# A change to a kernel

A Trainium2 kernel in raw Bass. Each change is traced through the code before it is run; then its result is given, and at the end why.

## The inputs

From the reference program:

~~~python
D_MODEL = 1024
BATCH = 1
SEQ = 256
DEPTH = 1
GDN_HEADS = 8
GDN_HEAD_DIM = 128
GDN_WIDTH = GDN_HEADS * GDN_HEAD_DIM
SSD_HEADS = 16
SSD_HEAD_DIM = 64
SSD_WIDTH = SSD_HEADS * SSD_HEAD_DIM
SSD_GROUPS = 2
SSD_STATE = 128
BC_WIDTH = SSD_GROUPS * SSD_STATE
MIX_WIDTH = GDN_WIDTH + SSD_WIDTH
CONV_K = 7
CHUNK = 64
N_EXPERTS = 16
EXPERT_FF = 512
EC_FACTOR = 2
EPS = 1e-6
DT_MIN = 1e-3
DT_MAX = 0.1
CONV_CH = 3 * GDN_WIDTH + SSD_WIDTH + 2 * BC_WIDTH
GATE_CH = GDN_WIDTH + SSD_WIDTH
SCALAR_CH = 4 * GDN_HEADS + 2 * SSD_HEADS
PROJ_OUT = CONV_CH + GATE_CH + SCALAR_CH
F32 = jnp.float32
DEPTH_2 = 2
BLOCK = 128
NEG = -1e30
MLA_HEADS = 8
MLA_Q_RANK = 256
MLA_KV_RANK = 128
MLA_NOPE = 64
MLA_ROPE = 32
MLA_V = 64
MLA_WIDTH = MLA_HEADS * MLA_V
ROPE_THETA = 10000.0
SWA_HEADS = 8
SWA_KV_HEADS = 2
SWA_GROUP = SWA_HEADS // SWA_KV_HEADS
SWA_HEAD_DIM = 64
SWA_WINDOW = 128
SWA_WIDTH = SWA_HEADS * SWA_HEAD_DIM
SWA_KV_WIDTH = SWA_KV_HEADS * SWA_HEAD_DIM
N_BRANCH = 3
def setup_inputs(seed=0):
    out = dict(first_inputs(seed))
    for name, value in second_inputs(seed + 1).items():
        if name != "x":
            out[name + "_2"] = value
    return out
def setup_inputs(seed=0):
    import zlib
    import numpy as np
    out = dict(_drawn_inputs(seed))
    spreads = {}
    factors = {'conv_b': 3.408,
     'gdn_norm_w': 4.728,
     'ssd_D': 5.606,
     'ssd_norm_w': 3.967,
     'norm2_w': 3.921,
     'b_ada_2': 2.773,
     'g_q_2': 8.0,
     'g_kv_2': 3.103,
     'sink_2': 28.578,
     'lam_k1_2': 8.0,
     'lam_k2_2': 19.842,
     'lam_q2_2': 2.817,
     'g_sub_2': 3.165}
    for name, (base, spread) in spreads.items():
        noise = np.random.default_rng([zlib.crc32(name.encode()), seed]).standard_normal(out[name].shape)
        drawn = base * np.exp(spread * noise) if base else spread * noise
        out[name] = __import__('jax').numpy.asarray(drawn.astype(out[name].dtype))
    for name, factor in factors.items():
        out[name] = (out[name] * factor).astype(out[name].dtype)
    return out
~~~

## The kernel

This version passes the check below. Parts that the changes do not touch are left out, as marked.

~~~python
import math
from contextlib import ExitStack
import concourse.bass as bass
from concourse import mybir
import numpy as np
P = 128
F32 = mybir.dt.float32
F32R = mybir.dt.float32r
ALU = mybir.AluOpType
ACT = mybir.ActivationFunctionType
AX_X = mybir.AxisListType.X
EPS = 1e-6
T = 256
TT = T // P
D = 1024
DK = D // P
GH, GD = 8, 128
# ... lines 18 to 32 left out
L2 = 2
HM, NOPE, ROPE, VM = 8, 64, 32, 64
QK_M = NOPE + ROPE
HS, KVS, DS = 8, 2, 64
HD, DD = 4, 64
# ... lines 38 to 41 left out
BRANCH = 512
RQ, RKV = 256, 128
BIAS_W = 3 * P
# ... lines 45 to 57 left out
MODS = 3 * DK
V_GSUB = V_BADA + L2 * MODS
V_C = V_GSUB + L2
class Steps:
    def __init__(self, sem, names):
        self.sem, self.names, self.n = sem, names.split(), 0
    def at(self, name, r=0):
        return r * len(self.names) + self.names.index(name) + 1
    def one(self, name):
        due = self.names[self.n % len(self.names)]
        assert due == name, (due, name)
        self.n += 1
        return 1
# ... lines 71 to 107 left out
SCALE_M = float(QK_M) ** -0.5
# ... lines 109 to 135 left out
def hybrid_kernel(nc, A, out, scratch):
# ... lines 137 to 142 left out
    with ctx:
        def sem(name):
            return ctx.enter_context(nc.semaphore(name))
# ... lines 146 to 151 left out
        bank = [ctx.enter_context(nc.psum_tensor(f"bank{i}", [P, 512], F32)) for i in range(8)]
# ... lines 153 to 159 left out
        xres = sb("xres", TT, D)
# ... lines 161 to 166 left out
        g_sub = sb("g_sub", L2)
# ... lines 168 to 171 left out
        with ExitStack() as st:
# ... lines 173 to 220 left out
            X, Y = ([four(free, 2048 + 1024 * i + 512 * s) for s in range(2)] for i in range(2))
# ... lines 222 to 233 left out
        g_post = sb("g_post", L2, D, where=post)
        bias = sb("bias", HS + HD, BIAS_W, where=post)
# ... lines 236 to 265 left out
        with ExitStack() as st:
# ... lines 267 to 273 left out
            oa = sb("oa", TT, BRANCH, where=st)
            oT, oT_r = twin("oT", BRANCH // P, T, where=st)
            oT_hi, xT_hi = (st.enter_context(nc.sbuf_tensor(n, [P, k, T], F32R)) for n, k in (("oT_hi", BRANCH // P), ("xT_hi", DK)))
            tmp = sb("tmp", 2, 512, where=st)
# ... lines 278 to 280 left out
            rr = sb("rr", TT, HS, where=st)
            krt = sb("krt", TT, ROPE, where=st)
            stat3 = sb("stat3", 16, where=st)
# ... lines 284 to 350 left out
        front_act = Steps(sem("front_act"), "rms n0 n1 n2 n3 n4 n5 n6 n7 beta eg ed")
# ... lines 352 to 410 left out
        rt_act = Steps(sem("rt_act"), "rms n0 n1 n2 n3 exp affT")
# ... lines 412 to 422 left out
        cmb_act = Steps(sem("cmb_act"), "rms")
# ... lines 424 to 427 left out
        xs_dve, os_dve = Steps(sem("xs_dve"), "x0 x1 x2 x3 y0 y1 y2 y3"), Steps(sem("os_dve"), "bank")
        pj_pe, pj_act = Steps(sem("pj_pe"), "job"), Steps(sem("pj_act"), "job")
        mp_act = Steps(sem("mp_act"), "rms c0 c1")
# ... lines 431 to 433 left out
        un_s, un_T, un_V = (Steps(sem(f"un_{x}"), "unit") for x in ("s", "T", "V"))
        un_max, un_a = Steps(sem("un_max"), "unit"), Steps(sem("un_a"), "unit")
        un_exp, un_pT = Steps(sem("un_exp"), "unit"), Steps(sem("un_pT"), "unit")
        gt_pe, gt_act = Steps(sem("gt_pe"), "group"), Steps(sem("gt_act"), "group")
        to_act, to_dve = Steps(sem("to_act"), "t"), Steps(sem("to_dve"), "ss o")
        ot_pe, ot_act = Steps(sem("ot_pe"), "bank"), Steps(sem("ot_act"), "bank")
# ... lines 440 to 447 stand in the diff
                return v.rearrange("p a n -> p (a n)")
            zb = z[b % 2]
            if b == 0:
                return [[("nat", 0, 512, t, [(cqkv[:, t, :], 0, 416, ACT.Copy, 1.0), (zb[:, t, 0:96], 416, 512, ACT.Silu, 1.0)]),
                         ("nat", 0, 416, t, [(zb[:, t, 96:512], 0, 416, ACT.Silu, 1.0)])] for t in range(TT)]
            if b == 1:
                return [[("T", i * 256, 256, None, [(flat(qbT[:, 2 * i:2 * i + 2, :]), 0, 512, ACT.Copy, DS ** -0.5)])
                         for i in range(2)],
                        [("T", 0, 128, None, [(kbT[:, 0, :], 0, 256, ACT.Copy, 1.0)]),
                         ("both", 0, 256, None, [(vb[:, t, :], 256 * t + 128, 256 * t + 256, ACT.Copy, 1.0) for t in range(TT)])],
                        [("nat", 0, 512, t, [(zb[:, t, :], 0, 512, ACT.Silu, 1.0)]) for t in range(TT)]]
            return [[("T", i * 256, 256, None, [(flat(dst[:, 2 * i:2 * i + 2, :]), 0, 512, ACT.Copy, s)]) for i in range(2)]
                    for dst, s in ((qcT, DD ** -0.5), (kcT, 1.0))] + \
                   [[("nat", 0, 512, t, [(vc[:, t, :], 0, 512, ACT.Copy, 1.0)]) for t in range(TT)]]
# ... lines 462 to 467 left out
        pj_before = [l * (4 + 8 + 6 + 6) for l in range(L2)]
# ... lines 469 to 484 left out
        def _(sp):
            sp.dma_start(xres[:], A["x"][0].rearrange("(t p) d -> p t d", p=P)).then_inc(load_x, 16)
# ... lines 487 to 491 left out
            for dst, name in ((brow, "dtb"), (arow, "alog"), (drow, "ssd_D")):
                lo = 0
                for part in (A[name] if isinstance(A[name], list) else [A[name]]):
                    n = part.shape[-1]
                    sp.dma_start(dst[:, lo:lo + n], part.to_broadcast([P, n])).then_inc(load_small, 16)
# ... lines 497 to 521 left out
        def _(pe):
# ... lines 523 to 548 left out
            def release(ins):
                if pending:
                    ins.then_inc(*pending.pop(0))
# ... lines 552 to 558 left out
            def tr(o, i):
                return release(nc.tensor.transpose(o, i, eye[0:i.shape[0], 0:i.shape[0]]))
# ... lines 561 to 672 left out
            def q4(b, i, n=1):
                return b[:, i * P:(i + n) * P]
# ... lines 675 to 871 left out
            mm(bank[5][0:HS + HD, :], relb[0:BUCKETS, :], rel_c[0:BUCKETS, P:P + 2 * T]).then_inc(pre_pe.sem, pre_pe.one("table"))
# ... lines 873 to 960 left out
            def at(pair, *index):
                return [v[index] for v in pair]
# ... lines 963 to 990 left out
            def normed_transposes(l, t):
                pe.wait_ge(ln_dve.sem, ln_dve.at(f"xn{t}", l))
                for i in range(2):
                    for j in range(4):
                        k = 4 * i + j
                        last = tr(q4(bank[2 * t + i], j), xn3[:, t, k * P:(k + 1) * P])
                    last.then_inc(ln_pe.sem, ln_pe.one(f"x{2 * t + i}"))
# ... lines 998 to 1018 left out
            for l in range(L2):
# ... lines 1020 to 1024 left out
                for b in range(3):
                    n_b = 3 * l + b
                    if b:
                        pe.wait_ge(gt_act.sem, groups(n_b))
                        pe.wait_ge(ot_act.sem, 2 * n_b)
# ... lines 1030 to 1098 left out
                            last.then_inc(tq_pe.sem, tq_pe.one("bank"))
# ... lines 1100 to 1105 left out
                    for it in range(UNITS + 2):
# ... lines 1107 to 1134 left out
                        elif b == 2:
                            t = it - UNITS
# ... lines 1137 to 1143 left out
                        if 1 <= it <= UNITS:
                            u = it - 1
# ... lines 1146 to 1148 left out
                            for j in range(2 if b == 2 else 4):
                                m, kt = j // 2, j % 2
                                last = tr(q4(bank[2 + u % 2], j), prob[:, u % 2, m, kt * P:(kt + 1) * P])
                            last.then_inc(un_T.sem, un_T.one("unit"))
                        if it >= 2:
                            u = it - 2
                            t, i = u // 4, u % 4
                            pe.wait_ge(un_pT.sem, 8 * n_b + u + 1)
                            for m in range(1 if b == 2 else 2):
                                h = 2 * i + m
                                for kt in range(TT):
                                    if b == 0:
                                        v_ = kvm[:, kt, h * P + NOPE:(h + 1) * P]
                                    elif b == 1:
                                        v_ = vb[:, kt, h // 4 * DS:(h // 4 + 1) * DS]
                                    else:
                                        v_ = vc[:, kt, i * P:(i + 1) * P]
# ... lines 1166 to 1173 stand in the diff
                    if b < 2:
                        take_split("w_in_2")
# ... lines 1176 to 1183 stand in the diff
                        last.then_inc(ot_pe.sem, ot_pe.one("bank"))
                    if b < 2:
# ... lines 1186 to 1195 stand in the diff
                            last = mm3(bank[i][:], at(os_, every, k, slice(t * P, (t + 1) * P)), at(ws[half], every, k),
                                       k == 0, k == BRANCH // P - 1)
                        last.then_inc(bo_pe.sem, bo_pe.one("q"))
                        if t:
                            part_read()
                for t in range(TT):
                    pe.wait_ge(bo_dve.sem, 12 * l + 8 + 2 * t + 2)
                    for i in range(2):
                        for j in range(4):
                            k = 4 * i + j
                            last = tr(q4(bank[2 * t + i], j), y[:, t, k * P:(k + 1) * P])
                        last.then_inc(yt_pe.sem, yt_pe.one("bank"))
                pe.wait_ge(gt_act.sem, groups_end(3 * l + 2))
                ws = []
                for t in range(TT):
                    pe.wait_ge(xs_dve.sem, xs_dve.at(f"y{2 * t + 1}", l))
                    for half in range(2):
                        if t == 0:
                            take_split("w_out_2")
# ... lines 1215 to 1228 stand in the diff
            def link(ins):
                n_chain[0] += 1
                ins.then_inc(act_chain, 1)
                act.wait_ge(act_chain, n_chain[0])
            def f(o, i, fn, scale=1.0, bias=0.0, **kw):
                return nc.scalar.activation(o, i, fn, scale=scale, bias=bias, **kw)
            def split_hi(h, most=99):
                for q in range(hi_done.n, min(2 * h + 2, 2 * len(parts_of), hi_done.n + most)):
                    n = parts_of[q // 2][0]
                    raw_, _, hi = piece(q)
                    if q % 2 == 0:
                        act.wait_ge(landed[slot[n]], arrived(n))
                        home, before = hi_home[q // 2]
                        if before is not None:
                            act.wait_ge(hi_read, before + 1)
                        elif home == "q0":
                            act.wait_ge(*block_free(max(m for m in range(n2) if slot[m] == RING - 1)))
                        if plan[n][0] == "w_out_2" and home == "q0":
                            act.wait_ge(un_V.sem, 8 * (3 * plan[n][1] + 3))
                        if home == "g":
                            act.wait_ge(bo_dve.sem, 12 * plan[n][1])
                    f(hi, raw_, ACT.Copy).then_inc(hi_done.sem, hi_done.one("piece"))
            def rms(ssq, r, n):
                return f(r, ssq, ACT.Sqrt, scale=1.0 / n, bias=EPS)
            act.wait_ge(load_x, 16)
            for t in range(TT):
                link(f(xn[:, t, :], xres[:, t, :], ACT.Square, accum_out=small[:, t:t + 1]))
            rms(small[:, 0:2], small[:, 2:4], D).then_inc(front_act.sem, front_act.one("rms"))
            act.wait_ge(front_dve.sem, front_dve.at("cols"))
            for k in range(DK):
                if k % 2 == 0:
                    act.wait_ge(front_pe.sem, front_pe.at(f"x{k // 2}"))
                f(xT[:, k, :], bank[k // 2][:, k % 2 * T:(k % 2 + 1) * T], ACT.Copy, scale=cols[:, V_N1 + k:V_N1 + k + 1]
# ... lines 1262 to 1270 left out
            link(f(sa[:], sa[:], ACT.Exp, scale=-1.0))
            f(sl[:], sa[:], ACT.Ln, bias=1.0).then_inc(front_sl, 1)
# ... lines 1273 to 1278 left out
            def squares(i):
                act.wait_ge(conv_out.sem, 2 * i + 2)
                f(nsq[i], cT[:, 2 * i:2 * i + 2, :].rearrange("p a n -> p (a n)"), ACT.Square).then_inc(norm_sq.sem, 1)
            def inverse_norms(i0):
# ... lines 1283 to 1287 left out
                for i in range(i0, i0 + 4):
                    f(nsq[i], nsq[i], ACT.Exp, scale=-0.5).then_inc(norm_act.sem, 1)
            act.wait_ge(margins, 1)
            for n in range(CT):
# ... lines 1292 to 1299 left out
                f(acc[:, i, :], raw[:, i, 0:T], ACT.Identity, scale=cols[:, V_CW + n:V_CW + n + 1],
                  bias=cols[:, V_CB + n:V_CB + n + 1]).then_inc(conv_tap0.sem, 1)
# ... lines 1302 to 1317 left out
            def nat_copy(i):
# ... lines 1319 to 1324 left out
                f(o, v, ACT.Copy).then_inc(nat_out.sem, 1)
            act.wait_ge(front_dve.sem, front_dve.at("done"))
            for h in range(GH):
# ... lines 1328 to 1330 left out
                for c in range(TT):
                    for d in range(2):
                        i = 2 * c + d
                        last = f(E[h % 2][:, i, :], bank[2 + h % 2][:, i * P:(i + 1) * P], ACT.Exp,
                                 bias=nbias[:, c, d * GH + h:d * GH + h + 1])
# ... lines 1336 to 1344 left out
            for r in range(GH // 2):
# ... lines 1346 to 1348 left out
                def rows_out(n):
                    act.wait_ge(ada_pe.sem, ada_pe.at("rows", n))
                    f(ntmp[:, n % 2, :], bank[6][:], ACT.Copy).then_inc(ada_act.sem, ada_act.one("rows"))
                rows_out(3 * r)
                rows_out(3 * r + 1)
                for s, h, p_, d_, a_, o_ in each():
                    act.wait_ge(p_.sem, p_.at("X5", r))
                    f(X[s], bank[1 + 3 * s][:].rearrange("p (i n) -> p i n", i=4), ACT.Copy).then_inc(a_.sem, a_.one("X5"))
                rows_out(3 * r + 2)
                for s, h, p_, d_, a_, o_ in each():
                    act.wait_ge(p_.sem, p_.at("Y6", r))
                    f(Y[s], bank[2 + 3 * s][:].rearrange("p (i n) -> p i n", i=4), ACT.Copy).then_inc(a_.sem, a_.one("Y6"))
# ... lines 1361 to 1368 left out
                for s, h, p_, d_, a_, o_ in each():
                    act.wait_ge(p_.sem, p_.at("Q2", r))
                    for i, (c, d) in enumerate(((1, 0), (0, 1))):
                        last = f(QS[s][:, c, :], bank[6 + s][:, i * P:(i + 1) * P], ACT.Copy,
                                 scale=eg[:, c, d * GH + h:d * GH + h + 1])
# ... lines 1374 to 1376 left out
            for t in range(TT):
                for h in range(GH):
                    last = f(cT[:, h, t * P:(t + 1) * P], onat[:, t, h * GD:(h + 1) * GD], ACT.Square,
                             accum_out=small[:, 8 + t * GH + h:9 + t * GH + h])
# ... lines 1381 to 1383 left out
            f(r_, r_, ACT.Exp, scale=-0.5).then_inc(mix_act.sem, mix_act.one("gdn"))
            def mix_copy(i):
                act.wait_ge(mixT_pe.sem, i + 1)
                b = bank[i % 4 if i >= 4 else 0]
                if i < 4:
                    f(mixT[:, 2 * i:2 * i + 2, :], b[:].rearrange("p (a n) -> p a n", a=2), ACT.Copy,
                      scale=cols[:, V_GDN:V_GDN + 1]).then_inc(mixT_act.sem, 1)
# ... lines 1391 to 1395 left out
            for u in range(8):
                act.wait_ge(ssd_min_pool.sem, u + 1)
                f(df[u % 2], df[u % 2], ACT.Exp).then_inc(ssd_act.sem, 1)
                if u % 2 == 0:
                    act.wait_ge(ssds_pe.sem, ssds_pe.at("h", u // 2))
                    f(hst[u // 2 % 2], bank[7][:], ACT.Copy).then_inc(ssds_act.sem, 1)
# ... lines 1402 to 1406 left out
            rms(r_, r_, MIX // 2 // SG).then_inc(mix_act.sem, mix_act.one("ssd"))
# ... lines 1408 to 1412 left out
            rms(small[:, 0:2], small[:, 2:4], D).then_inc(rt_act.sem, rt_act.one("rms"))
# ... lines 1414 to 1422 left out
            f(affT[0:NE, :], bank[5][0:NE, 0:T], ACT.Copy).then_inc(rt_act.sem, rt_act.one("affT"))
            for k in range(DK):
                act.wait_ge(gat_pe.sem, k + 1)
                f(xsT[:, k, :], bank[k % 4][:], ACT.Copy, scale=n2_rows[:, k:k + 1]).then_inc(gat_act.sem, 1)
            act.wait_ge(pre_dve.sem, pre_dve.at("lam"))
            f(lsum[:], lsum[:], ACT.Exp).then_inc(pre_act.sem, pre_act.one("lam"))
            def bias_out(h):
                act.wait_ge(pre_pe.sem, pre_pe.at(f"b{h}"))
                f(bias[:, h, :], bank[3 + 3 * (h % 2)][:, 0:BIAS_W], ACT.Copy).then_inc(pre_act.sem, pre_act.one(f"b{h}"))
            for h in range(HS + HD):
                bias_out(h)
            for gi in range(NE // EG):
# ... lines 1435 to 1439 left out
                f(hidT[:, gi % 2, :], bank[2][:], ACT.Copy).then_inc(ex_act.sem, ex_act.one("hT"))
                act.wait_ge(ex_pe.sem, ex_pe.at("y1", gi))
                f(ysb[:, gi, 512:1024], bank[5][:], ACT.Copy).then_inc(ex_act.sem, ex_act.one("y1"))
            split_hi(1)
            for t in range(TT):
                act.wait_ge(cmb_dve.sem, cmb_dve.at(f"h{t}"))
                link(f(xn2[:, t, :], xres[:, t, :], ACT.Square, accum_out=small[:, t:t + 1]))
            rms(small[:, 0:2], small[:, 2:4], D).then_inc(cmb_act.sem, cmb_act.one("rms"))
            read = [0]
            def hi_before(n):
                split_hi(read[0] + n)
                read[0] += n
            def do_job(job):
                act.wait_ge(pj_pe.sem, pj_act.n + 1)
                o = bank_of(pj_act.n)
                for dst, lo, hi, fn, s in job[4]:
                    last = f(dst, o[:, lo:hi], fn, scale=s)
                last.then_inc(pj_act.sem, pj_act.one("job"))
            def ln_squares(l, t):
# ... lines 1459 to 1462 left out
                link(f(xn3[:, t, :], xres[:, t, :], ACT.Square, accum_out=small[:, t:t + 1]))
                rms(small[:, t:t + 1], small[:, 2 + t:3 + t], D).then_inc(ln_rms.sem, ln_rms.one(f"t{t}"))
            def ln_copies(l, t):
                for i in range(2):
                    act.wait_ge(ln_pe.sem, ln_pe.at(f"x{2 * t + i}", l))
                    for j in range(4):
                        k = 4 * i + j
                        last = f(xT[:, k, t * P:(t + 1) * P], bank[2 * t + i][:, j * P:(j + 1) * P], ACT.Identity,
                                 scale=s_col[:, l, k:k + 1], bias=modc[:, l * MODS + k:l * MODS + k + 1])
                    last.then_inc(ln_act.sem, ln_act.one(f"n{2 * t + i}"))
            def latent_squares(t):
                act.wait_ge(pj_act.sem, pj_act.n)
                for i, (lo, n) in enumerate(((0, RQ), (RQ, RKV))):
                    last = f(tmp[:, 0, 0:n], cqkv[:, t, lo:lo + n], ACT.Square, accum_out=stat3[:, 2 * i + t:2 * i + t + 1])
# ... lines 1477 to 1480 left out
            split_hi(3)
            ln_copies(0, 1)
            for l in range(L2):
                for b in range(3):
                    n_b = 3 * l + b
                    if n_b >= 2:
                        act.wait_ge(to_dve.sem, to_dve.at("o", 2 * (n_b - 2) + 1))
                    if b == 0:
                        (first, second), (third, fourth) = proj_jobs(0)
# ... lines 1490 to 1495 stand in the diff
                        rms(stat3[:, 2:4], stat3[:, 6:8], RKV).then_inc(mp_act.sem, mp_act.one("rms"))
                        do_job(fourth)
                        read[0] += 4
                        split_hi(read[0] + 1)
                    for section in proj_jobs(b)[1:] if b else []:
                        for j, job in enumerate(section):
                            if job[0] == "T":
                                hi_before(1)
                            elif job[0] == "nat" and j == 0:
                                hi_before(2)
                            do_job(job)
                        split_hi(read[0] + 1)
                    if b == 0:
                        act.wait_ge(mp_pe.sem, mp_pe.at("c0", l))
                        for i in range(2):
                            v = V_GQ + 2 * l + i
                            last = f(cqT[:, i, :], bank[0][:, i * T:(i + 1) * T], ACT.Copy, scale=cols[:, v:v + 1])
                        last.then_inc(mp_act.sem, mp_act.one("c0"))
                        act.wait_ge(mp_pe.sem, mp_pe.at("c1", l))
                        f(cqT[:, 2, :], bank[1][:, 0:T], ACT.Copy, scale=cols[:, V_GKV + l:V_GKV + l + 1]
                          ).then_inc(mp_act.sem, mp_act.one("c1"))
                        for dst, widths in ((qm, ((0, 512), (512, 256))), (kvm, ((0, 512), (512, 512)))):
                            for t in range(TT):
                                for lo, n in widths:
                                    do_job((0, 0, 0, 0, [(dst[:, t, lo:lo + n], 0, n, ACT.Copy, 1.0)]))
                        for i in range(8):
                            act.wait_ge(tq_pe.sem, 8 * l + i + 1)
                            dst = qmT if i < 4 else kmT
                            f(dst[0:QK_M, 2 * (i % 4):2 * (i % 4) + 2, :], bank[i % 2][0:QK_M, :].rearrange("p (a n) -> p a n", a=2),
                              ACT.Copy).then_inc(tq_act.sem, tq_act.one("bank"))
# ... lines 1526 to 1529 left out
                            f(gs[:, t, 0:512], bank[2 + t][:], ACT.Sigmoid).then_inc(gt_act.sem, gt_act.one("group"))
                    def token_extras(t):
                        r = 2 * n_b + t
                        if b == 1:
# ... lines 1534 to 1541 stand in the diff
                            f(z[b % 2][:, t, :], bank[6 + t][:], ACT.Silu).then_inc(gt_act.sem, gt_act.one("group"))
                    def gates_out(half):
                        if n_b:
                            act.wait_ge(bo_dve.sem, 4 * n_b)
                        for t in range(TT):
# ... lines 1547 to 1549 left out
                    for it in range(UNITS + 1):
                        if it < UNITS:
                            u, t, i = it, it // 4, it % 4
# ... lines 1553 to 1555 left out
                            elif n_b:
                                act.wait_ge(un_T.sem, 8 * n_b - 1 + u)
                            for m in range(2):
                                src = bank[u % 2][:, m * T:(m + 1) * T] if b == 0 else prob[:, u % 2, m, :]
                                last = f(prob[:, u % 2, m, :], src, ACT.Exp, scale=SCALE_M if b == 0 else 1.0,
                                         bias=nmx[:, u % 2, m:m + 1], accum_out=ssum[:, t, 2 * i + m:2 * i + m + 1])
                            last.then_inc(un_exp.sem, un_exp.one("unit"))
                            if u >= 2:
                                split_hi(read[0] + u // 2 + 1, 1)
                            if b == 2 and u in (3, 7):
                                z_out() if u == 3 else gates_out(0)
                            elif u == 7 or b and u == 3:
                                gates_out(u // 4)
                        if it >= 1:
                            u = it - 1
                            act.wait_ge(un_T.sem, 8 * n_b + u + 1)
                            if 8 * n_b + u >= 2:
                                act.wait_ge(un_V.sem, 8 * n_b + u - 1)
                            w_ = 2 * P if b == 2 else 4 * P
                            f(probT[:, u % 2, 0:w_], bank[2 + u % 2][:, 0:w_], ACT.Copy).then_inc(un_pT.sem, un_pT.one("unit"))
                        if it == UNITS - 1:
                            token_extras(0)
# ... lines 1578 to 1593 stand in the diff
                    hi_before(2)
                    if b == 2:
                        split_hi(read[0] + 1)
                for i in range(4):
                    t, half = i // 2, i % 2
                    act.wait_ge(yt_pe.sem, 4 * l + i + 1)
                    f(xT_hi[:, 4 * half:4 * half + 4, t * P:(t + 1) * P], bank[i][:].rearrange("p (a n) -> p a n", a=4), ACT.Copy
                      ).then_inc(yt_act.sem, yt_act.one("bank"))
                hi_before(4)
                for t in range(TT):
                    for half in range(2):
                        act.wait_ge(w2_pe.sem, 4 * l + 2 * t + half + 1)
# ... lines 1606 to 1612 stand in the diff
                        if t == 0:
                            split_hi(read[0])
                        ln_squares(l + 1, t)
                        if t == 0:
                            split_hi(read[0] + 1)
                        ln_copies(l + 1, t)
                        if t == 0:
                            split_hi(read[0] + 3)
        @block.vector
        def _(dve):
            n_chain = [0]
            def link(ins):
                n_chain[0] += 1
                ins.then_inc(dve_chain, 1)
                dve.wait_ge(dve_chain, n_chain[0])
            def split_lo(h, most=99):
                for q in range(lo_done.n, min(2 * h + 2, 2 * len(parts_of), lo_done.n + most)):
                    raw_, lo, hi = piece(q)
                    dve.wait_ge(hi_done.sem, q + 1)
                    tt(lo, raw_, hi.bitcast(F32), ALU.subtract).then_inc(lo_done.sem, lo_done.one("piece"))
            def split(x, hi, lo, done, step):
                link(nc.vector.tensor_copy(hi, x))
                tt(lo, x, hi.bitcast(F32), ALU.subtract).then_inc(done.sem, done.one(step))
            def inverse(v):
                link(nc.vector.reciprocal(v, v))
            tt, ts, stt = nc.vector.tensor_tensor, nc.vector.tensor_scalar, nc.vector.scalar_tensor_tensor
            nc.vector.memset(raw[:], 0.0).then_inc(margins, 1)
            nc.vector.memset(one32[:], 1.0 / 32).then_inc(c_ready, 1)
            dve.wait_ge(front_act.sem, front_act.at("rms"))
# ... lines 1642 to 1646 left out
            for t in range(TT):
                ts(xn[:, t, :], xres[:, t, :], small[:, 2 + t:3 + t], None, ALU.mult
# ... lines 1649 to 1654 left out
            tt(sz[:, :, 0:NSC], scal[:, :, 2 * GH:SCAL], brow[:].unsqueeze(1).to_broadcast(both), ALU.add).then_inc(front_sz, 1)
            dve.wait_ge(front_sz, 1)
            dve.wait_ge(front_sl, 1)
            link(stt(out=dt[:], in0=sz[:], scalar=0.0, in1=sl[:], op0=ALU.max, op1=ALU.add))
# ... lines 1659 to 1665 left out
            tt(ed[:], cs[:, 2], gc[:], ALU.subtract).then_inc(front_dve.sem, front_dve.one("gc"))
# ... lines 1667 to 1680 left out
            for n in conv_mine(False):
                dve.wait_ge(conv_tap0.sem, n + 1)
                for j in range(1, CONV_K):
                    ins = stt(out=acc[:, n % 4, :], in0=raw[:, n % 4, j:j + T], scalar=tap(n, j), in1=acc[:, n % 4, :],
# ... lines 1685 to 1687 left out
                ins.then_inc(conv_dve.sem, 1)
# ... lines 1689 to 1747 left out
            for r in range(GH // 2):
# ... lines 1749 to 1786 left out
                for s, h, p_, d_, a_, o_ in each():
                    dve.wait_ge(p_.sem, p_.at("o", r))
                    dve.wait_ge(a_.sem, a_.at("Q2", r))
                    tt(onat[:, :, h * GD:(h + 1) * GD], bank[3 * s][:, 0:2 * P].rearrange("p (c n) -> p c n", c=TT),
                       QS[s][:], ALU.add).then_inc(d_.sem, d_.one("o"))
# ... lines 1792 to 1874 left out
            dve.wait_ge(rt_act.sem, rt_act.at("rms"))
# ... lines 1876 to 1888 left out
            tt(aff[:], lg, stat[:, 0:2].unsqueeze(2).to_broadcast(te), ALU.subtract).then_inc(rt_dve.sem, rt_dve.one("max"))
# ... lines 1890 to 1892 left out
            tt(aff[:], aff[:], stat[:, 4:6].unsqueeze(2).to_broadcast(te), ALU.mult).then_inc(rt_dve.sem, rt_dve.one("aff"))
# ... lines 1894 to 1919 left out
            nc.vector.tensor_reduce(lsum[:].rearrange("p a l -> p (a l)"), lam[:, 0:2].rearrange("p a l n -> p (a l) n"),
                                    AX_X, ALU.add).then_inc(pre_dve.sem, pre_dve.one("lam"))
# ... lines 1922 to 1947 left out
            for i in range(4):
                t, half = i // 2, i % 2
                dve.wait_ge(cmb_pe.sem, i + 1)
                v = xres[:, t, half * 512:(half + 1) * 512]
                last = tt(v, v, bank[i][:], ALU.add)
                if half:
                    last.then_inc(cmb_dve.sem, cmb_dve.one(f"h{t}"))
            split_lo(0)
# ... lines 1956 to 1959 left out
            for t in range(TT):
                stt(out=xres[:, t, :], in0=xres[:, t, :], scalar=small[:, 2 + t:3 + t], in1=f_norm[:], op0=ALU.mult,
                    op1=ALU.mult).then_inc(cmb_dve.sem, cmb_dve.one(f"done{t}"))
            def rotate(x1, x2, shape, o1, o2):
                c = [rot[:, :, i * 16:(i + 1) * 16] for i in range(2)]
                if len(shape) == 4:
                    c = [v.unsqueeze(2).to_broadcast(shape) for v in c]
                n = 256 if len(shape) == 4 else 32
                w = [tmp[:, i // 2, (i % 2) * 256:(i % 2) * 256 + n] for i in range(4)]
                w = [v.rearrange("p (t h n) -> p t h n", t=TT, n=16) if len(shape) == 4 else v.rearrange("p (t n) -> p t n", t=TT)
# ... lines 1970 to 1974 left out
                tt(o1, w[0], w[1], ALU.subtract)
                link(tt(o2, w[2], w[3], ALU.add))
            def normed_tokens(l, t):
                dve.wait_ge(ln_rms.sem, ln_rms.at(f"t{t}", l))
                inverse(small[:, 2 + t:3 + t])
                ts(xn3[:, t, :], xres[:, t, :], small[:, 2 + t:3 + t], None, ALU.mult).then_inc(ln_dve.sem, ln_dve.one(f"xn{t}"))
            def split_tokens(l, t):
                for i in range(2):
                    dve.wait_ge(ln_act.sem, ln_act.at(f"n{2 * t + i}", l))
                    k, n = slice(4 * i, 4 * i + 4), slice(t * P, (t + 1) * P)
                    split(xT[:, k, n], xT_hi[:, k, n], xT_r[:, k, n], xs_dve, f"x{2 * t + i}")
            read = 0
            split_lo(read + 1)
            for t in range(TT):
                normed_tokens(0, t)
            split_tokens(0, 0)
            split_lo(read + 3)
            split_tokens(0, 1)
            for l in range(L2):
# ... lines 1994 to 1999 stand in the diff
                        for t in range(TT):
                            for i, (lo, n) in enumerate(((0, RQ), (RQ, RKV))):
                                last = ts(cqkv[:, t, lo:lo + n], cqkv[:, t, lo:lo + n], stat3[:, 4 + 2 * i + t:5 + 2 * i + t], None,
                                          ALU.mult)
                        last.then_inc(mp_dve.sem, mp_dve.one("cn"))
                        read += 4
                        split_lo(read + 1)
# ... lines 2007 to 2012 left out
                        for t in range(TT):
                            nc.vector.tensor_copy(kv[:, t, :, 0:NOPE], kvm[:, t, :].rearrange("p (h n) -> p h n", h=HM)[:, :, 0:NOPE])
                            last = nc.vector.tensor_copy(kv[:, t, :, NOPE:QK_M],
                                                         krt[:, t, :].unsqueeze(1).to_broadcast([P, HM, ROPE]))
                        last.then_inc(mp_dve.sem, mp_dve.one("rope"))
                    if b:
                        read += sum(-(-DK * n // HI) for _, n in SECTIONS[b][1:3])
                        split_lo(read + 1)
                    def maxima(u):
# ... lines 2022 to 2027 left out
                        if b:
# ... lines 2029 to 2031 left out
                            bv = bias[:, 2 * i:2 * i + 2, w0:w0 + T] if b == 1 else \
                                bias[:, HS + i:HS + i + 1, w0:w0 + T].to_broadcast([P, 2, T])
                            for m in range(2):
                                last = tt(prob[:, u % 2, m, :], bank[m][:, 0:T], bv[:, m, :], ALU.add)
                            link(last)
                            s_ = prob[:, u % 2]
                        link(nc.vector.tensor_reduce(nmx[:, u % 2, :], s_, AX_X, ALU.max))
                        if b == 1:
                            link(tt(nmx[:, u % 2, :], nmx[:, u % 2, :], sink[:, l, 2 * i:2 * i + 2], ALU.max))
                        ins = ts(nmx[:, u % 2, :], nmx[:, u % 2, :], -SCALE_M if b == 0 else -1.0, None, ALU.mult)
                        if b == 1:
                            link(ins)
                            ins = tt(smx[:, t, 2 * i:2 * i + 2], nmx[:, u % 2, :], sink[:, l, 2 * i:2 * i + 2], ALU.add)
                        ins.then_inc(un_max.sem, un_max.one("unit"))
                    def differ(u):
# ... lines 2047 to 2052 left out
                        link(ts(p1, p1, r_[:, 1:2], None, ALU.mult))
                        stt(out=p0, in0=p0, scalar=r_[:, 0:1], in1=p1, op0=ALU.mult, op1=ALU.add
                            ).then_inc(un_a.sem, un_a.one("unit"))
                    def token_out(t):
                        dve.wait_ge(un_V.sem, 8 * n_b + 4 * t + 4)
# ... lines 2058 to 2075 stand in the diff
                                link(tt(ssum[:, t, :], ssum[:, t, :], smx[:, t, :], ALU.add))
                            nc.vector.reciprocal(rr[:, t, :], ssum[:, t, :]).then_inc(to_dve.sem, to_dve.one("ss"))
                            dve.wait_ge(to_dve.sem, to_dve.at("ss", 2 * n_b + t))
                            link(tt(o.rearrange("p (h n) -> p h n", h=HM), bank[4 + t][:].rearrange("p (h n) -> p h n", h=HM),
                                    rr[:, t, :].unsqueeze(2).to_broadcast([P, HM, 64]), ALU.mult))
                        tt(o, o, z[b % 2][:, t, :], ALU.mult).then_inc(to_dve.sem, to_dve.one("o"))
                    for it in range(UNITS + 1):
                        if it >= 3:
                            split_lo(read + (it - 1) // 2 + 1, 1)
                        if it < UNITS:
                            maxima(it)
# ... lines 2087 to 2104 stand in the diff
                        half, t = (i % 2, i // 2) if b == 2 else (i // 2, i % 2)
                        if i == 2:
                            split_lo(read + (3 if b == 2 else 2))
                        dve.wait_ge(bo_pe.sem, 4 * n_b + i + 1)
                        v, gv = y[:, t, half * 512:(half + 1) * 512], gs[:, t, half * 512:(half + 1) * 512]
                        if b == 0:
                            ins = tt(v, gv, bank[i][:], ALU.mult)
                        else:
                            link(tt(tmp[:, i % 2, :], gv, bank[i][:], ALU.mult))
                            ins = tt(v, v, tmp[:, i % 2, :], ALU.add)
                        ins.then_inc(bo_dve.sem, bo_dve.one("q"))
                    read += 2
                    if b < 2:
                        split_lo(read + 1)
                for i in range(4):
                    t, half = i // 2, i % 2
                    dve.wait_ge(yt_act.sem, 4 * l + i + 1)
                    k, n = slice(4 * half, 4 * half + 4), slice(t * P, (t + 1) * P)
                    tt(xT_r[:, k, n], bank[i][:].rearrange("p (a n) -> p a n", a=4), xT_hi[:, k, n].bitcast(F32), ALU.subtract
                       ).then_inc(xs_dve.sem, xs_dve.one(f"y{i}"))
# ... lines 2125 to 2137 stand in the diff
                            last.then_inc(w2_dve.sem, w2_dve.one(f"x{t}"))
                    if l < L2 - 1:
                        if t == 0:
                            split_lo(read)
                        normed_tokens(l + 1, t)
                        if t == 0:
                            split_lo(read + 1)
                        split_tokens(l + 1, t)
                        if t == 0:
                            split_lo(read + 3)
        @block.gpsimd
        def _(pool):
            n_chain = [0]
            def link(ins):
                n_chain[0] += 1
                ins.then_inc(pool_chain, 1)
                pool.wait_ge(pool_chain, n_chain[0])
            prod = late[0][:].rearrange("p (a n) -> p a n", a=2)
            for n in conv_mine(True):
                pool.wait_ge(conv_tap0.sem, n + 1)
                for j in range(1, CONV_K):
                    link(nc.gpsimd.tensor_scalar(prod[:, j % 2], raw[:, n % 4, j:j + T], tap(n, j), None, ALU.mult))
                    ins = nc.gpsimd.tensor_tensor(acc[:, n % 4, :], acc[:, n % 4, :], prod[:, j % 2], ALU.add)
                    if j < CONV_K - 1:
                        link(ins)
                ins.then_inc(conv_pool.sem, 1)
# ... lines 2164 to 2184 left out
            for r in range(GH // 2):
                for s in range(2):
                    h, p_, o_ = 2 * r + s, gdn_pe[s], gdn_pool[s]
                    for src, dst, step, read in ((Xc, Xf, "X", "P5"), (Yc, Yf, "Y", "Y5")):
                        if r:
                            pool.wait_ge(p_.sem, p_.at(read, r - 1))
# ... lines 2191 to 2232 left out
            pool.dma_start(scratch[0:HS + HD, :], table[0:HS + HD, :]).then_inc(table_out, 16)
# ... lines 2234 to 2268 left out
~~~

## The check

Each version is built for the chip and then run in the instruction-level simulator with its race detector on. The run must end, and the outputs must be finite and agree with the reference within bounds. A version can fail by a data race, a semaphore race, a deadlock, NaN or inf, wrong values, a read of memory that it has not written, or a refusal by the build. The simulator fills memory that was never written with NaN and refuses most reads of bytes that still belong to an earlier tile.

## Change 1, to the kernel above

~~~diff
--- before.py
+++ after.py
@@ -440,8 +440,9 @@
         bo_pe, bo_dve = Steps(sem("bo_pe"), "q"), Steps(sem("bo_dve"), "q")
         yt_pe, yt_act = Steps(sem("yt_pe"), "bank"), Steps(sem("yt_act"), "bank")
         w2_pe = Steps(sem("w2_pe"), "q")
-        w2_act = Steps(sem("w2_act"), "rms0 rms1")
+        w2_act = Steps(sem("w2_act"), "half0 rms0 half1 rms1")
         w2_dve = Steps(sem("w2_dve"), "x0 x1")
+        w2_u = Steps(sem("w2_u"), "u00 u01 u10 u11")
         swapped, x_done = sem("swapped"), sem("x_done")
         def proj_jobs(b):
             def flat(v):
@@ -1166,8 +1167,14 @@
                                     o = bank[4 + t][:, i * P:(i + 1) * P] if b == 2 else bank[4 + t][:, h * 64:(h + 1) * 64]
                                     last = mm(o, probT[:, u % 2, (2 * m + kt) * P:(2 * m + kt + 1) * P], v_, kt == 0, kt == 1)
                             last.then_inc(un_V.sem, un_V.one("unit"))
+                    def tile_transposes(t):
+                        pe.wait_ge(to_dve.sem, to_dve.at("o", 2 * n_b + t))
+                        for j in range(4):
+                            last = tr(q4(bank[4 + t], j), oa[:, t, j * P:(j + 1) * P])
+                        last.then_inc(ot_pe.sem, ot_pe.one("bank"))
                     if b == 2:
                         w = next_part()
+                        tile_transposes(0)
                         for t in range(TT):
                             gate_sums(w, t, 1, bank[6 + t])
                         part_read()
@@ -1176,8 +1183,9 @@
                         pe.wait_ge(gt_act.sem, groups_end(n_b))
                         channel_job(next_part(), 2 * P, job_bank())
                         part_read()
-                    pe.wait_ge(to_dve.sem, to_dve.at("o", 2 * n_b + 1))
-                    for i in range(2):
+                    if b < 2:
+                        pe.wait_ge(to_dve.sem, to_dve.at("o", 2 * n_b + 1))
+                    for i in range(2 if b < 2 else 0):
                         for j in range(4):
                             ft, t = 2 * i + j // 2, j % 2
                             last = tr(q4(bank[4 + i], j), oa[:, t, ft * P:(ft + 1) * P])
@@ -1186,10 +1194,14 @@
                         channel_job(next_part(), 2 * P, job_bank())
                         part_read()
                     take_split(("w_o_mla_2", "w_o_swa_2", "w_o_diff_2")[b])
-                    pe.wait_ge(os_dve.sem, 2 * n_b + 2)
+                    pe.wait_ge(os_dve.sem, 2 * n_b + (1 if b == 2 else 2))
                     ws = []
                     for i in range(4):
                         half, t = (i % 2, i // 2) if b == 2 else (i // 2, i % 2)
+                        if b == 2 and i == 1:
+                            tile_transposes(1)
+                        elif b == 2 and i == 2:
+                            pe.wait_ge(os_dve.sem, 2 * n_b + 2)
                         if t == 0:
                             ws.append(next_part())
                         for k in range(BRANCH // P):
@@ -1215,14 +1227,14 @@
                         for c in range(2):
                             if t == 0:
                                 ws.append(next_part())
+                            elif l < L2 - 1 and half and c:
+                                normed_transposes(l + 1, 0)
                             for k in range(DK):
                                 last = mm3(bank[4 + 2 * half + t][:, c * T:(c + 1) * T], at(xs, every, k, slice(t * P, (t + 1) * P)),
                                            at(ws[2 * half + c], every, k), k == 0, k == DK - 1)
                             if t:
                                 part_read()
                         last.then_inc(w2_pe.sem, w2_pe.one("q"))
-                if l < L2 - 1:
-                    normed_transposes(l + 1, 0)
         @block.scalar
         def _(act):
             n_chain = [0]
@@ -1490,6 +1502,7 @@
                         do_job(first)
                         latent_squares(0)
                         do_job(second)
+                        split_hi(read[0] + 4)
                         do_job(third)
                         latent_squares(1)
                         rms(stat3[:, 0:2], stat3[:, 4:6], RQ)
@@ -1534,8 +1547,20 @@
                             act.wait_ge(un_max.sem, 8 * n_b + 4 * t + 4)
                             f(smx[:, t, :], smx[:, t, :], ACT.Exp).then_inc(to_act.sem, to_act.one("t"))
                         elif b == 2:
-                            act.wait_ge(to_dve.sem, to_dve.at("ss", r))
+                            act.wait_ge(un_V.sem, 8 * n_b + 4 * t + 4)
+                            act.wait_ge(ot_pe.sem, 2 * n_b)
+                            for h in range(HD):
+                                link(f(oa[:, t, h * P:(h + 1) * P], bank[4 + t][:, h * P:(h + 1) * P], ACT.Square,
+                                       accum_out=rr[:, t, h:h + 1]))
                             rms(rr[:, t, 0:HD], rr[:, t, 0:HD], 2 * DD).then_inc(to_act.sem, to_act.one("t"))
+                    def heads_out(i):
+                        act.wait_ge(ot_pe.sem, 2 * n_b + i + 1)
+                        if b == 2:
+                            o = oT_hi[:, :, i * P:(i + 1) * P]
+                        else:
+                            o = oT_hi[:, 2 * i:2 * i + 2, :]
+                        f(o, bank[4 + i][:].rearrange("p (a n) -> p a n", a=o.shape[1]), ACT.Copy,
+                          scale=g_sub[:, l:l + 1] if b == 2 else 1.0).then_inc(ot_act.sem, ot_act.one("bank"))
                     def z_out():
                         for t in range(TT):
                             act.wait_ge(gt_pe.sem, groups(n_b) + t + 1)
@@ -1578,16 +1603,16 @@
                     if b == 2:
                         split_hi(read[0] + 5)
                     read[0] += 6 if b == 2 else 4
+                    if b == 2:
+                        heads_out(0)
                     token_extras(1)
                     if b == 2:
                         gates_out(1)
                     if b < 2:
                         hi_before(1)
                         do_job(proj_jobs(b + 1)[0][0])
-                    for i in range(2):
-                        act.wait_ge(ot_pe.sem, 2 * n_b + i + 1)
-                        f(oT[:, 2 * i:2 * i + 2, :], bank[4 + i][:].rearrange("p (a n) -> p a n", a=2), ACT.Copy,
-                          scale=g_sub[:, l:l + 1] if b == 2 else 1.0).then_inc(ot_act.sem, ot_act.one("bank"))
+                    for i in range(2) if b < 2 else [1]:
+                        heads_out(i)
                     if b < 2:
                         hi_before(1)
                         do_job(proj_jobs(b + 1)[0][1])
@@ -1606,7 +1631,9 @@
                         c = 8 + 2 * t
                         link(f(oa[:, half, :], bank[4 + 2 * half + t][:], ACT.Square, accum_out=stat3[:, c + half:c + half + 1]))
                         if half == 0:
-                            link(f(stat3[:, c:c + 1], stat3[:, c:c + 1], ACT.Identity, scale=1.0 / D, bias=EPS))
+                            f(stat3[:, c:c + 1], stat3[:, c:c + 1], ACT.Identity, scale=1.0 / D, bias=EPS
+                              ).then_inc(w2_act.sem, w2_act.one(f"half{t}"))
+                            act.wait_ge(w2_act.sem, w2_act.n)
                     f(stat3[:, 12 + t:13 + t], stat3[:, c + 1:c + 2], ACT.Sqrt, scale=1.0 / D, bias=stat3[:, c:c + 1]
                       ).then_inc(w2_act.sem, w2_act.one(f"rms{t}"))
                     if l < L2 - 1:
@@ -1994,6 +2021,7 @@
                 for b in range(3):
                     n_b = 3 * l + b
                     if b == 0:
+                        split_lo(read + 4)
                         dve.wait_ge(mp_act.sem, mp_act.at("rms", l))
                         inverse(stat3[:, 4:8])
                         rotate(cqkv[:, :, 384:400], cqkv[:, :, 400:416], [P, TT, 16], krt[:, :, 0:16], krt[:, :, 16:32])
@@ -2058,18 +2086,14 @@
                         dve.wait_ge(un_exp.sem, 8 * n_b + 4 * t + 4)
                         if n_b:
                             dve.wait_ge(ot_pe.sem, 2 * n_b)
+                        o = oa[:, t, :]
                         if b == 2:
                             dve.wait_ge(gt_act.sem, groups(n_b) + t + 1)
-                        o = oa[:, t, :]
-                        if b == 2:
-                            link(nc.vector.tensor_copy(o, bank[4 + t][:]))
-                            link(tt(tmp[:, 0, :], o, o, ALU.mult))
-                            nc.vector.tensor_reduce(rr[:, t, 0:HD], tmp[:, 0, :].rearrange("p (h n) -> p h n", h=HD), AX_X, ALU.add
-                                                    ).then_inc(to_dve.sem, to_dve.one("ss"))
                             dve.wait_ge(to_act.sem, to_act_at[n_b] + t + 1)
-                            ov = o.rearrange("p (h n) -> p h n", h=HD)
                             inverse(rr[:, t, 0:HD])
-                            link(tt(ov, ov, rr[:, t, 0:HD].unsqueeze(2).to_broadcast([P, HD, P]), ALU.mult))
+                            tt(o.rearrange("p (h n) -> p h n", h=HD), bank[4 + t][:].rearrange("p (h n) -> p h n", h=HD),
+                               rr[:, t, 0:HD].unsqueeze(2).to_broadcast([P, HD, P]), ALU.mult).then_inc(to_dve.sem, to_dve.one("ss"))
+                            dve.wait_ge(to_dve.sem, to_dve.at("ss", 2 * n_b + t))
                         else:
                             if b == 1:
                                 dve.wait_ge(to_act.sem, to_act_at[n_b] + t + 1)
@@ -2087,18 +2111,29 @@
                         if it and b == 2:
                             differ(it - 1)
                         if it == UNITS - 1:
+                            split_lo(read + it // 2 + 1, 1)
                             token_out(0)
+                    def heads_split(i):
+                        dve.wait_ge(ot_act.sem, 2 * n_b + i + 1)
+                        if b == 2:
+                            n = slice(i * P, (i + 1) * P)
+                            ins = stt(out=oT_r[:, :, n], in0=bank[4 + i][:].rearrange("p (a n) -> p a n", a=4), scalar=g_sub[:, l:l + 1],
+                                      in1=oT_hi[:, :, n].bitcast(F32), op0=ALU.mult, op1=ALU.subtract)
+                        else:
+                            k = slice(2 * i, 2 * i + 2)
+                            ins = tt(oT_r[:, k, :], bank[4 + i][:].rearrange("p (a n) -> p a n", a=2), oT_hi[:, k, :].bitcast(F32),
+                                     ALU.subtract)
+                        ins.then_inc(os_dve.sem, os_dve.one("bank"))
                     if b == 2:
                         split_lo(read + 5)
+                        heads_split(0)
                     token_out(1)
                     read += 6 if b == 2 else 4
                     if b < 2:
                         split_lo(read + 1)
                         read += 2
-                    for i in range(2):
-                        dve.wait_ge(ot_act.sem, 2 * n_b + i + 1)
-                        split(oT[:, 2 * i:2 * i + 2, :], oT_hi[:, 2 * i:2 * i + 2, :], oT_r[:, 2 * i:2 * i + 2, :],
-                              os_dve, "bank")
+                    for i in range(2) if b < 2 else [1]:
+                        heads_split(i)
                     split_lo(read + 1)
                     dve.wait_ge(gt_act.sem, groups_end(n_b))
                     for i in range(4):
@@ -2125,13 +2160,16 @@
                 split_lo(read + 3)
                 read += 4
                 for t in range(TT):
-                    dve.wait_ge(w2_act.sem, w2_act.at(f"rms{t}", l))
+                    for half in range(2):
+                        dve.wait_ge(w2_act.sem, w2_act.at(("half", "rms")[half] + str(t), l))
+                        tt(tmp[:, half, :], bank[4 + 2 * half + t][:], g_post[:, l, half * 512:(half + 1) * 512], ALU.mult
+                           ).then_inc(w2_u.sem, w2_u.one(f"u{t}{half}"))
                     inverse(stat3[:, 12 + t:13 + t])
+                    dve.wait_ge(w2_u.sem, w2_u.at(f"u{t}1", l))
                     for half in range(2):
                         cols_ = slice(half * 512, (half + 1) * 512)
-                        link(stt(out=tmp[:, half, :], in0=bank[4 + 2 * half + t][:], scalar=stat3[:, 12 + t:13 + t],
-                                 in1=g_post[:, l, cols_], op0=ALU.mult, op1=ALU.mult))
-                        last = tt(xres[:, t, cols_], xres[:, t, cols_], tmp[:, half, :], ALU.add)
+                        last = stt(out=xres[:, t, cols_], in0=tmp[:, half, :], scalar=stat3[:, 12 + t:13 + t], in1=xres[:, t, cols_],
+                                   op0=ALU.mult, op1=ALU.add)
                         if l == L2 - 1:
                             last.then_inc(x_done, 1)
                         elif half:
~~~

### Trace

1. The hunks in order:
   - `w2_act` becomes `half0 rms0 half1 rms1`, and `w2_u` is new.
   - PE adds `tile_transposes(t)`: it writes bank 4+t, reads `oa`, waits `to_dve` and increments `ot_pe`.
   - For b == 2 it is called with 0 after `w = next_part()`. The old transposes remain only for b < 2.
   - The b == 2 output product starts at `os_dve` 2n_b+1. It calls `tile_transposes(1)` at i == 1 and waits for 2n_b+2 at i == 2.
   - `normed_transposes(l + 1, 0)` moves ahead of the last w_out quarter.
   - ACT adds `split_hi(read[0] + 4)` in b == 0, squares banks 4+t into `oa` and `rr`, and has `heads_out`. For b == 2 `heads_out(0)` precedes `token_extras(1)`.
   - The w2 `half` step gets its own increment.
   - DVE adds two early `split_lo` calls, a new `token_out` body, `heads_split`, and `tmp` products before the `inverse`.

2. Squares in `token_extras`. Does ACT overwrite `oa` or `rr` too early? It waits `un_V` at 8n_b+4t+4, so bank 4+t is complete. It also waits `ot_pe` at 2n_b, which PE reaches only after `to_dve` "o" of the previous branch, so DVE is finished with `rr` and PE with `oa`. DVE reads `rr` and the bank after `to_act_at[n_b] + t + 1`, and the squares are linked before that increment. `accum_out` fills one column per head, and 2*DD = 128 is the head width. Closed by these waits.

3. New `token_out`. The product takes one PSUM input (bank 4+t) and an SBUF broadcast, writes `oa`, and increments "ss". DVE waits "ss", then multiplies by `z` and increments "o". The Steps order "ss o" is kept, and ACT's removed wait on "ss" has no other use in the printed ACT lines. The `gt_act` wait for `z` stays.

4. `heads_out` and `heads_split`. For b == 2 slot j of bank 4+t holds channel tile j of token tile t, and `oT_hi[:, :, i*P:(i+1)*P]` is [P, 4, 128], so the layout matches. DVE forms bank * g_sub minus hi, with PSUM as its only PSUM tensor. Can ACT overwrite `oT_hi` while PE still reads it for the previous branch? `ot_pe` follows `to_dve` "o", which follows DVE's `bo_pe` waits for that branch. Ordered. DVE's reads of banks 4 and 5 are covered by PE's `os_dve` waits before later writes.

5. w2. `rms{t}` follows `half{t}`, so at(("half","rms")[half]+t) names the right steps. ACT's square of half 0 finishes before DVE reads bank 4+t; half 1 uses bank 6+t. `tmp` is written, `w2_u` is waited at u{t}1, and then `stt` reads it from SBUF. Since ACT increments `half{t}` and waits on it, Sqrt sees its bias. Closes.

6. Moved `normed_transposes(l+1, 0)`. It needs `ln_dve` xn0, which needs x0 from the t == 0 quarter pair. At the last quarter (t = 1, half = 1, c = 1), `w2_pe` has been raised for both t = 0 banks, so ACT and DVE can reach it. The transposes write banks 0 and 1; `yt_act` and `xs_dve` y0, y1 precede the products. No cycle in the printed lines.

7. Now the b == 2 part order. Which weight part does PE need before `tile_transposes(1)`? Let R be `read[0]` when the units begin. A part is at most 256 columns of w_in (ACT counts 2 for a 512-wide nat section, 1 for a 256-wide T job, 4 for w_out). A check over a layer: w_in gives 4 + 12 gate + 5 + 8 = 29 parts, w_o 6 and w_out 4, total 39. The ACT counts give 4 + 8 + 11 + 12 + 4 = 39. So `read` is the exact index of the next unread part. For b == 2, z takes 2 parts and the gates 4: R to R+5, the last being `w = next_part()`. The w_o_diff halves are therefore R+6 and R+7.

8. How far does ACT split before `heads_out(1)`? `split_hi(h)` runs q up to 2h+2, which is parts 0 to h.
   - After the sections: R+1.
   - In the units, `split_hi(read[0] + u // 2 + 1, 1)` gives one piece each: u = 2 and 3 finish R+2, u = 4 and 5 finish R+3, u = 6 and 7 finish R+4.
   - Then `split_hi(read[0] + 5)` reaches R+5, and `read[0]` becomes R+6.
   - Next come `heads_out(0)`, `token_extras(1)`, `gates_out(1)` and `heads_out(1)`. The `hi_before(1)` there is under `if b < 2`.
   - Only after `heads_out(1)` does `hi_before(2)` split R+6.

   The new early split in b == 0 raises only part 4 of that branch and adds no lead here.

9. And DVE? The loop reaches read + (8-1)//2 + 1 = R+4; the new call at it = 7 also aims at R+4. `split_lo(read + 5)` reaches R+5. Then come `heads_split(0)`, `token_out(1)` and `heads_split(1)`, and only afterwards `split_lo(read + 1)`, with read = R+6. So neither hi nor lo of R+6 exists before the second head tile is handled.

10. PE for b == 2: after `os_dve` 2n_b+1, trip i = 0 has t = 0, so it runs `ws.append(next_part())`, part R+6, and uses it in `mm3`. Trip i = 1 calls `tile_transposes(1)`, which raises `ot_pe` to 2n_b+2. The body of `next_part` is left out; its products need the hi and lo written by ACT and DVE, so it has to wait on that split. With n_b = 2: PE waits for the R+6 split; ACT's `heads_out(1)` waits `ot_pe` ≥ 6 while PE has raised it to 5; DVE's `heads_split(1)` waits `ot_act` ≥ 6, also 5. Does any other line split R+6? None on ACT or DVE between these points. Previously both transposes stood before the first w_o `next_part`, so ACT and DVE passed and then split R+6. The cycle is closed by the change.

11. Branches 0 and 1 do not meet this: their transposes still precede the product, and `hi_before(1)` twice reaches R+6 before `hi_before(2)`. The other new accesses in steps 2 to 6 hold. The certain event is the first b == 2 pass of layer 0: PE, ACT and DVE wait on each other on every schedule. The remaining doubt is the unseen body of `next_part`. The forecast is a deadlock.

Verdict before the run: it deadlocks (chance of passing: 7 in 100).

### Result

The version deadlocked.

~~~text
DeadlockException: Deadlock detected!
simulate(): machine quiescent with 46 timeline(s) still parked — deadlock:
  core 0 I-10142: parked on SemWait { wait: SyncWait { sync_type: semaphore, id: 227, ant_name: Some("ot_act"), wait_mode: sem_ge_imm, wait_value: Some(6), wait_reg: None }, receive_overhead_ns: 7 }
  core 0 I-11155: parked on SemWait { wait: SyncWait { sync_type: semaphore, id: 209, ant_name: Some("pj_act"), wait_mode: sem_ge_imm, wait_value: Some(39), wait_reg: None }, receive_overhead_ns: 8 }
  core 0 I-321: parked on SemWait { wait: SyncWait { sync_type: semaphore, id: 113, ant_name: Some("hi_read"), wait_mode: sem_ge_imm, wait_value: Some(33), wait_reg: None }, receive_overhead_ns: 0 }
  core 0 I-4417: parked on SemWait { wait: SyncWait { sync_type: semaphore, id: 112, ant_name: Some("lo_done"), wait_mode: sem_ge_imm, wait_value: Some(68), wait_reg: None }, receive_overhead_ns: 29 }
[cut]
~~~

## Trying a fix

Step 10 found it. With R = 27, part R+6 is 33, so PE's likely wait is `lo_done` 68 = 2*34. DVE waits `ot_act` 6 in `heads_split(1)`. Both splits of part 33 must precede the second head tile; the overlap can stay.

~~~diff
--- before.py
+++ after.py
@@ -1612,4 +1612,6 @@
                         hi_before(1)
                         do_job(proj_jobs(b + 1)[0][0])
+                    if b == 2:
+                        split_hi(read[0])
                     for i in range(2) if b < 2 else [1]:
                         heads_out(i)
@@ -2133,4 +2135,6 @@
                         split_lo(read + 1)
                         read += 2
+                    if b == 2:
+                        split_lo(read)
                     for i in range(2) if b < 2 else [1]:
                         heads_split(i)
~~~

Both counters stand at R+6 there, so exactly part 33 is split; PE runs trip 0, transposes tile 1, and only then asks for part 34, which the old calls split. The counters and step orders stay. Doubt remains over the left-out buffer homes and `pending` increments, which the delayed `hi_read` may tie up, and over the moved `normed_transposes` and later races that the deadlock hid. A pass is more likely than not. Chance of passing: 72 in 100.

The patched version failed with a data race.

~~~text
RaceCondition: Single-core race (core 0)
WRITE(tmp) without proper synchronization with prior op READ(tmp) which is DVE instruction #1099, but this WRITE is only synchronized with DVE instructions through #1098.
Prior Instruction I-10826 : DVE TensorScalarPtr wait:S[w2_u]>=6 out=[dt.float32@xres_set:[[2048, 128], [1, 512]]] in=[dt.float32@tmp_set:[[1024, 128], [1, 512]], dt.float32@stat3_set+12:[[16, 128], [1, 1]], dt.float32@xres_set:[[2048, 128], [1, 512]]] op0=AluOpType.mult reverse0=False op1=AluOpType.add reverse1=False apply_transpose=False is_tensor_scalar_addr=False is_scalar_tensor_tensor=True is_tensor_tensor_scan=False negate_second_output=False  update:S[x_done]++1
[cut]
~~~

### A second try, on top of the first

The deadlock over part 33 is gone; a race it hid now shows. I-10826 waits `w2_u` ≥ 6, that is `u01` with l = 1 (4 + 2), and raises `x_done`: it is the last layer's `stt` for t = 0, half 0, reading `tmp[:, 0, :]`. The change moved the product into `tmp` without a link on its reader. At t = 1 DVE waits only ACT's `half1` before it writes `tmp[:, 0, :]` again; that step depends on bank 5, not on the `stt`. Program order on DVE is no completion wait. Half 1 has the same slip. In layer 0 `normed_tokens(l + 1, 0)` stands between, waiting `ln_rms`, likely ordered by ACT after `w2_dve` x0. The last layer lacks this. Each `stt` there already raises `x_done`, so waiting for two increments before t = 1 covers both halves and needs no new semaphore.

~~~diff
--- before.py
+++ after.py
@@ -2165,4 +2165,6 @@
                 read += 4
                 for t in range(TT):
+                    if l == L2 - 1 and t:
+                        dve.wait_ge(x_done, 2 * t)
                     for half in range(2):
                         dve.wait_ge(w2_act.sem, w2_act.at(("half", "rms")[half] + str(t), l))
~~~

For t = 1 the wait is `x_done` ≥ 2, which the two `stt` of t = 0 supply, so both halves of `tmp` have been read before either is rewritten. Both increments precede the wait in DVE's own order, so it adds no cycle, and the later increments come after it. The remaining risk is a left-out increment of `x_done`, or a fault in the last steps or the values. Chance of passing: 88 in 100.

The patched version passed the check.

The run confirms both repairs: the splits of part 33 end the deadlock, and the `x_done` wait orders the reuse of `tmp`. The patched version was not run on a chip. The patch cures both faults and keeps the change. Half 0 needed only the first `x_done` increment, so a wait for `half + 1` inside the `half` loop would do. Layer 0 needs no such wait: the linked `inverse` in `normed_tokens(l + 1, 0)` stands after both `stt` of t = 0 and covers them before t = 1 writes `tmp`. The second try says that the change moved the product into `tmp` without a link on its reader. The product went to `tmp` before the change too, and its reader had no link then either. What the change moved is the product's place relative to `inverse`.

## Why change 1 failed

Each queue executes its waits in order, as the code shows, so a split that stands behind a wait cannot help to satisfy it. Before change 1 both transposes preceded the first product. The Trainium skill's page on hangs lists unsatisfiable semaphore waits as a cause, so a chip would hang too.

The second fault has its own rule: a buffer that compute instructions read and write may be written again only after a completion wait or an explicit drain that covers its last reader, on the same engine as well. The race detector enforces it. Before the change, `inverse(stat3[:, 12 + t:13 + t])` preceded every write of `tmp` in the loop. Its `link` increments `dve_chain` after the readers of the previous t and then waits, which covers them. The change moved the products ahead of that `inverse` and left nothing in its place in the last layer.

The trace in hindsight. Steps 8 to 10 decided the deadlock, and their counts hold.

Step 5 is incomplete where it ends in "Closes": it follows `tmp` from the product to `stt` within one t, but not from that `stt` to the product of the next t. Step 11 is therefore false in "The other new accesses in steps 2 to 6 hold".

Step 10 rested on the left-out body of `next_part`, inferring that it waits for the split. The `lo_done` wait fits that, and the first patch removed the deadlock. Step 6 saw "No cycle in the printed lines" for the moved `normed_transposes`; the patched version keeps that move and passes, so it closes as well. The owners of the `pj_act` and `hi_read` waits are not settled by the message.

To carry over. When a producer's step is moved behind its first use of a new weight part, check on every helping queue whether the split of that part stands before or after that queue's wait on the moved step, and count the part index to be sure. When a write is moved ahead of a linked instruction, check also that the buffer's last readers, those of the previous trip included, are still covered by a completion wait or an explicit drain.
